# A change to a kernel

A Trainium2 kernel in raw Bass. Each change is traced through the code before it is run; then its result is given, and at the end why.

## The inputs

From the reference program:

~~~python
D_MODEL = 2048
BATCH = 1
SEQ = 256
DEPTH = 2
N_A_LAYERS = max(DEPTH // 2, 1)
N_B_LAYERS = DEPTH - N_A_LAYERS
SSM_EXPAND = 2
D_INNER = SSM_EXPAND * D_MODEL
SSM_HEAD_DIM = 64
SSM_HEADS = D_INNER // SSM_HEAD_DIM
SSM_GROUPS = 8
D_STATE = 128
D_CONV = 4
CHUNK = 128
GN = SSM_GROUPS * D_STATE
CONV_DIM = D_INNER + 2 * GN
D_IN_PROJ = D_INNER + CONV_DIM + SSM_HEADS
ATT_HEAD_DIM = 64
ATT_HEADS = D_MODEL // ATT_HEAD_DIM
KV_HEADS = 4
Q_PER_KV = ATT_HEADS // KV_HEADS
Q_WIDTH = ATT_HEADS * ATT_HEAD_DIM
KV_WIDTH = KV_HEADS * ATT_HEAD_DIM
WINDOW = 128
ROT_DIM = ATT_HEAD_DIM // 4
ROPE_THETA = 500000.0
ALPHA = (2.0 * DEPTH) ** 0.25
BETA = (8.0 * DEPTH) ** -0.25
EPS = 1e-5
DEPTH_2 = 1
N_MIXERS = 2
GRID_W = 64
NA_HEADS = 16
NA_HEAD_DIM = D_MODEL // NA_HEADS
WIN_H = 8
WIN_W = 16
ML_PROJ_FACTOR = 2
ML_INNER = ML_PROJ_FACTOR * D_MODEL
ML_HEADS = 4
ML_HEAD_DIM = ML_INNER // ML_HEADS
ML_QKV_BLOCK = 4
ML_CONV_K = 4
ML_CHUNK = 64
MLP_HIDDEN = 4 * D_MODEL
def setup_inputs(seed=0):
    out = dict(first_inputs(seed))
    for name, value in second_inputs(seed + 1).items():
        if name != "x":
            out[name + "_2"] = value
    return out
def setup_inputs(seed=0):
    import zlib
    import numpy as np
    out = dict(_drawn_inputs(seed))
    spreads = {}
    factors = {'a_conv_b': 5.252,
     'a_norm_w': 7.383,
     'kv_b': 8.0,
     'b_q_bias': 8.0,
     'b_sinks': 8.0,
     'norm_mix_2': 7.775,
     'norm_mlp_2': 9.415,
     'na_q_gain_2': 8.0,
     'na_k_gain_2': 8.0,
     'na_rel_bias_2': 2.903}
    for name, (base, spread) in spreads.items():
        noise = np.random.default_rng([zlib.crc32(name.encode()), seed]).standard_normal(out[name].shape)
        drawn = base * np.exp(spread * noise) if base else spread * noise
        out[name] = __import__('jax').numpy.asarray(drawn.astype(out[name].dtype))
    for name, factor in factors.items():
        out[name] = (out[name] * factor).astype(out[name].dtype)
    return out
~~~

## The kernel

This version passes the check below. Parts that the changes do not touch are left out, as marked.

~~~python
import numpy as np
import concourse.bass as bass
from concourse import mybir
from concourse.alu_op_type import AluOpType as ALU
from contextlib import ExitStack
F32 = mybir.dt.float32
F32R = mybir.dt.float32r
I32 = mybir.dt.int32
ACT = mybir.ActivationFunctionType
AX = mybir.AxisListType
P = 128
T = 256
# ... lines 13 to 18 left out
SPAN = 40
KEYS = 4 * SPAN
EDGE = 4 * (SPAN - 32)
MAGIC = 12582912.0
CST = {"ident": (0, 128), "causal": (128, 384), "swa": (512, 384), "invf": (896, 8)}
CST_N = 904
# ... lines 25 to 32 left out
    before = np.where(i[None, :] <= i[:, None], 0.0, NEG)
# ... lines 34 to 49 left out
def plan():
# ... lines 51 to 79 left out
    for half in range(2):
        woven(features("w1", 16 * half, "w_1"), features("w1", 16 * half + 1, "w_1"))
        for n in range(2, 16):
            slots.extend(features("w1", 16 * half + n, "w_1"))
        held_back(*[unit("w2", 4 * half + n, "w_2", 64 * half + 16 * n, 32, apart="end" if half and n == 3 else None) for n in range(4)])
    visits = []
    i = 0
    while i < len(slots):
# ... lines 88 to 99 left out
        elif units[u].apart == "start" and j == 0:
# ... lines 101 to 108 left out
        elif units[u].apart == "end" and j == n - NH:
# ... lines 110 to 113 left out
        elif j == n - 1:
# ... lines 115 to 119 left out
def marks(units, slots, visits):
    last = {}
    for v, (_, _, products) in enumerate(visits):
        for m, (i, k, t, p) in enumerate(products):
# ... lines 124 to 127 left out
    for n, at in enumerate(sorted(set(last.values()))):
        count[at] = n + 1
    for key, at in last.items():
# ... lines 131 to 143 left out
    def advance(orders, done, reach, limit=None):
# ... lines 145 to 159 left out
            high.append(("w", on["high"], None))
            on["high"] += 1
    for i in range(1, 4):
        advance(out[0], 0, i + 1)
    done = 0
    for orders, (i, limit, _) in zip(out, visits):
        done = min(i, done + 2)
        advance(orders, done, done + (NL if i > 3 else 5), limit)
    return out
UNITS, SLOTS, VISITS = plan()
MARK, USED, END, AT = marks(UNITS, SLOTS, VISITS)
FEED = feed(SLOTS, VISITS)
INDEX = {(x.stage, x.n): u for u, x in enumerate(UNITS)}
ORDER = [(g, n) for g in range(GROUPS) for n in ("B", "C", "x0", "x1", "x2", "x3", "z0", "z1", "z2", "z3")]
def ended(stage, n, half=1):
    return AT[INDEX[stage, n], half]
# ... lines 176 to 182 stand in the diff
TURNED = turned_tiles()
TURNED_AT = {(k, t): n + 1 for n, (ks, ts) in enumerate(TURNED) for k in ks for t in ts}
SEMS = ("act", "dve",
        "second", "high", "low", "weights", "x_high", "x_low",
        "par", "cst", "wd", "wd_high", "wd_low", "cwb",
        "ones", "dt_raw", "dt_in", "dt_e", "dt_al", "dt", "dt_t", "dt_tok", "da", "cum_ps", "cum_sb", "decs", "cum_out", "cum_in",
        "part", "sum", "ev", "conv", "tanh", "made", "cb_ps", "cb", "xc_ps", "xc", "dec", "mm", "y_ps", "ysum", "gated", "sq", "ssum", "ms", "rr", "rr_ps", "yn",
        "y_high", "y_low",
        "xres", "x1_out", "x1_in", "gb", "kvb", "res", "centred", "ln_ps", "ln_ev", "ln_high", "ln_low", "affine", "cols", "pos", "rope",
        "kv", "krows", "kt_ps", "kt", "qb0", "qb1", "qadd", "roped", "qt_ps", "qt", "sc_ps", "sm", "es", "e_es", "ex", "pn", "pt_ps", "pt", "o_ps", "ot",
        "gpart", "gsum", "g_tanh", "g_z", "g_high", "g_low",
        "squares", "r1", "r2", "v2", "zeros", "bias0", "bias1", "hsq", "hr", "hn", "kq_ps", "kq_t", "s2_ps", "s2", "nm2", "ex2", "pn2", "p2_ps", "p2", "edges", "o2_ps",
        "o_high", "o_low", "x3r", "x3_out", "x3_in", "x3_ps", "x3_high", "x3_low",
        "hpart", "hsum", "hsqr", "h_high", "h_low", "w2r", "out")
class Waits:
    def __init__(self, eng, own=None):
        self.eng, self.mine, self.seen, self.told = eng, own, {}, 0
    def wait_ge(self, sem, n):
        if self.seen.get(sem.name, 0) < n:
            self.eng.wait_ge(sem, n)
            self.seen[sem.name] = n
    def own(self, instruction):
        instruction.then_inc(self.mine, 1)
        self.told += 1
        return self.told
# ... lines 208 to 210 left out
    def at(self, visit, steps):
        self.work.append([visit, steps])
# ... lines 213 to 223 left out
def build(nc, a):
    ctx = ExitStack()
    with ctx:
        S = {name: ctx.enter_context(nc.semaphore("s_" + name)) for name in SEMS}
# ... lines 228 to 241 left out
        ps = ctx.enter_context(nc.psum_tensor("ps", [P, 8, 512], F32))
# ... lines 243 to 256 left out
        cst = keep("cst", [P, CST_N])
# ... lines 258 to 296 left out
        kt = Region(area.at, 4096)("kt", [P, 4, T])
# ... lines 298 to 305 left out
        ot = area("ot", [P, 16, T])
        qt = area("qt", [P, 2, 512])
        qT = area("qT", [P, 4, T])
        qb = area("qb", [P, 2, 512])
        sms = att("sms", [P, 8, 384])
        red = att("red", [P, 2, 5, 4, 2])
        pts = [att(f"pt{i}", [P, 384]) for i in range(2)] + [area(f"pt{i}", [P, 384]) for i in range(2, 4)]
        area = Region(REST, RESTN)
        bias = area("bias", [P, 2, 4, 2 * KEYS])
# ... lines 315 to 329 left out
        def C(name):
            o, n = CST[name]
            return cst[:, o:o + n]
# ... lines 333 to 337 left out
        ident = C("ident")
# ... lines 339 to 376 left out
        def halves(i):
            return [slice(0, 512), slice(512, 1024)] if i == 0 else [slice(0, 1024)]
        def high_at(i, k=1):
            return i + 2 if i or k else 1
        def in_reach(i):
            return sm2[:, i, :].rearrange("p (t z) -> p t z", t=2)
        def by_columns(z):
            return z.rearrange("p k (r c) -> p k c r", r=4)
        def in_columns(z):
            return z.rearrange("p k (c r) -> p k c r", r=4)
        def by_rows(z):
            return z.rearrange("p k (c r) -> p k r c", r=4)
        def in_rows(z):
            return z.rearrange("p k (r c) -> p k r c", r=4)
        def chunk(k):
# ... lines 392 to 401 stand in the diff
            both = ps[:, 6 + k % 4 // 2, :].rearrange("p (k t) -> p k t", k=2)
            hi, lo = (z[:, k:k + 2, :] for z in (ohi, olo))
            return both, hi, lo
        def sync_program(eng):
            w = Waits(eng)
            side = Side()
            def fetch(kind, i, n):
                if kind == "x":
                    k = slice(i, i + n)
                    eng.dma_start(xraw[:, k, :], a["xt"][:, k, :]).then_inc(s_x[chunk(i)], 16)
                    return
                c = halves(i)[n or 0]
                if i >= NL:
                    w.wait_ge(S["weights"], USED[i - NL])
                u, j = SLOTS[i]
# ... lines 417 to 425 left out
            for v, orders in enumerate(FEED):
                for order in orders[0]:
                    fetch(*order)
                if v == 4:
                    eng.dma_start(par[:, :], a["par"]).then_inc(S["par"], 16)
                    eng.dma_start(cst[:, :], a["cst"]).then_inc(S["cst"], 16)
# ... lines 432 to 435 left out
        def gpsimd_program(eng):
# ... lines 437 to 449 left out
            for n, name in enumerate(("ln_g", "ln_b")):
# ... lines 451 to 457 left out
            w.wait_ge(S["affine"], 8)
# ... lines 459 to 465 left out
            w.wait_ge(S["ot"], 8)
            for n, name in enumerate(("ln_g", "ln_b")):
# ... lines 468 to 470 left out
            for n in range(4):
                if n > 1:
                    w.wait_ge(S["s2"], 4 * (n - 2) + 4)
                eng.dma_start(bias[:, n % 2, :, :].rearrange("p h k -> p (h k)"), a["bias"][n, :, :]).then_inc(S[f"bias{n % 2}"], 16)
# ... lines 475 to 483 left out
        def scalar_program(eng):
# ... lines 485 to 487 left out
            def act(func, out, x, **kw):
                return eng.activation(out, x, func, **kw)
            def copy(out, x, **kw):
                return eng.activation(out, x, ACT.Copy, **kw)
            def high(kind, i, n):
                if kind == "x":
                    k = slice(i, i + n)
                    w.wait_ge(s_x[chunk(i)], 16)
                    copy(xhi[:, k, :], xraw[:, k, :]).then_inc(S["x_high"], 1)
# ... lines 497 to 501 left out
                copy(whi[:, i % NH, c], raw[:, i % NL, c]).then_inc(S["high"], 1)
            def time_steps():
                w.wait_ge(S["wd"], 16)
                copy(wdhl[:, :, 0, :], wd[:, :, :]).then_inc(S["wd_high"], 1)
# ... lines 506 to 510 left out
                act(ACT.Exp, e1, e1, scale=-1.0).then_inc(S["dt_e"], 1)
                w.wait_ge(S["par"], 16)
                act(ACT.Exp, al, R("alog", rows=64)).then_inc(S["dt_al"], 1)
            def copy_others(u, out, columns=False, rows=False):
# ... lines 515 to 517 left out
                if columns:
                    return copy(in_columns(out), by_columns(others))
                if rows:
                    return copy(in_rows(out), by_rows(others))
                return copy(out, others)
            def in_proj(n):
# ... lines 524 to 529 left out
                for b, (g, x) in enumerate(blocks_of[n]):
                    if x[0] == "z":
                        w.wait_ge(S["gated"], 4 * (g - 1) + int(x[1]) + 1)
                        copy(place(g, x), sums[:, n % 2, b, :], scale=0.5).then_inc(S["ev"], 1)
# ... lines 534 to 540 left out
                    act(ACT.Identity, place(g, x), sums[:, n % 2, b, :], bias=shift, scale=t[3]).then_inc(S["ev"], 1)
                yield 3
                for b, x in enumerate(blocks_of[n]):
# ... lines 544 to 547 left out
                    else:
                        act(ACT.Tanh, th[:, b, :], sums[:, n % 2, b, :], scale=0.5).then_inc(S["tanh"], 1)
            def scan(g):
                for h in range(8):
# ... lines 552 to 557 left out
                    for t in range(2):
                        q = own(act(ACT.Relu, arg[:, h % 2, t * P:t * P + P], c[:, t * P:t * P + P], bias=decs[:, t, H:H + 1], scale=-1.0))
                    w.wait_ge(S["mm"], H - 1)
                    act(ACT.Exp, dec[:, h % 2, P:T], c[:, P:T], bias=decs[:, 2, H:H + 1])
                    w.wait_ge(mine, q)
                    act(ACT.Exp, dec[:, h % 2, :].rearrange("p (b q) -> p b q", b=3)[:, 0:3:2, :],
                        arg[:, h % 2, :].rearrange("p (b q) -> p b q", b=2), scale=-1.0).then_inc(S["dec"], 1)
# ... lines 565 to 572 left out
                for j in range(4):
                    w.wait_ge(S["yn"], 4 * g + j + 1)
                    copy(yhi[:, 4 * g + j, :], y2[:, j, :]).then_inc(S["y_high"], 1)
            def turned(layer, n):
                at = 11 * layer + n
                ks, tiles = TURNED[n]
                width = P * len(tiles)
                buf, bank = lnt[:, at % 4, :], ps[:, 4 + at % 4, :]
                if layer == 0:
                    w.wait_ge(S["par"], 16)
                else:
                    w.wait_ge(S["cols"], 2)
                w.wait_ge(S["ln_low"], at - 3)
                w.wait_ge(S["ln_ps"], at + 1)
                for j, k in enumerate(ks):
                    scale, shift = (R("g0", k), R("b0", k)) if layer == 0 else (gm[:, k:k + 1], bm[:, k:k + 1])
                    last = act(ACT.Identity, buf[:, j * width:j * width + width], bank[:, j * width:j * width + width], scale=scale, bias=shift)
                last.then_inc(S["ln_ev"], 1)
                w.wait_ge(S["ln_ev"], at + 1)
                copy(xhi[:, ks[0]:ks[-1] + 1, tiles[0] * P:tiles[-1] * P + P],
                     buf[:, 0:width * len(ks)].rearrange("p (k t) -> p k t", k=len(ks))).then_inc(S["ln_high"], 1)
            def square(c):
                for t in range(2):
                    m = 2 * c + t
                    w.wait_ge(S["squares"], m)
                    act(ACT.Square, junk[:, :], res[:, t, 512 * (c % 4):512 * (c % 4) + 512], accum_out=sqs[:, t, c % 4:c % 4 + 1]).then_inc(S["squares"], 1)
            def layer_norm(layer):
                yield 4
                for n in range(3):
                    turned(layer, n)
                yield 3
                for n in (3, 5, 7, 9):
                    turned(layer, n)
                    turned(layer, n + 1)
                    yield 2
                if layer == 1:
                    yield 2
                    for c in range(4):
                        w.wait_ge(S["affine"], 8 + 2 * c + 2)
                        square(c)
                        yield
            def keys():
                yield 7
                for half in range(2):
                    w.wait_ge(S["kt_ps"], half + 1)
# ... lines 618 to 646 stand in the diff
                yield
                w.wait_ge(S["roped"], 5)
                w.wait_ge(S["g_low"], n - 1)
                copy_others(INDEX["gate", n], gate[:, n % 2, 0, :].rearrange("p (k t) -> p k t", k=2), columns=True).then_inc(S["gpart"], 1)
                yield 2
                w.wait_ge(S["gsum"], n + 1)
                act(ACT.Tanh, gate[:, n % 2, 1, :], gate[:, n % 2, 0, :], scale=0.5).then_inc(S["g_tanh"], 1)
                yield 2
                w.wait_ge(S["g_z"], n + 1)
                copy(ghi[:, 2 * n:2 * n + 2, :], gate[:, n % 2, 0, :].rearrange("p (k t) -> p k t", k=2)).then_inc(S["g_high"], 1)
            def values(n):
                u = INDEX["v2", n]
                w.wait_ge(S["r1"], 1)
                for t in range(2):
                    w.wait_ge(S["weights"], END[u, t])
                    act(ACT.Identity, v2[:, t, 512 * n:512 * n + 512], ps[:, banks(u)[t], :], scale=r1[:, t:t + 1]).then_inc(S["v2"], 1)
                yield
            def head_norm(m):
# ... lines 665 to 667 left out
                for t in range(2):
                    for h in range(4):
# ... lines 670 to 672 left out
                        act(ACT.Square, junk[:, 0:P], ps[:, banks(u)[t], h * P:h * P + P], accum_out=hs[:, c:c + 1]).then_inc(S["hsq"], 1)
# ... lines 674 to 676 left out
                for t in range(2):
                    for h in range(4):
                        c = 4 * t + h
                        act(ACT.Identity, kq[:, m % 2, t, h * P:h * P + P], ps[:, banks(u)[t], h * P:h * P + P], scale=hr[:, c:c + 1]).then_inc(S["hn"], 1)
                    yield 1 if t == 0 else 3
                w.wait_ge(S["s2_ps"], 4 * (m // 2))
                for half in range(2):
                    w.wait_ge(S["kq_ps"], 2 * m + half + 1)
                    o = ps[:, 4 + half, :]
                    if m % 2 == 0:
                        w.wait_ge(S["r1"], 3)
                        act(ACT.Identity, kT2[:, 2 * half:2 * half + 2, :], o.rearrange("p (j t) -> p j t", j=2), scale=gqk).then_inc(S["kq_t"], 1)
                    else:
                        copy(qT2[:, 2 * half:2 * half + 2, :], o.rearrange("p (j t) -> p j t", j=2)).then_inc(S["kq_t"], 1)
            def near(n):
                nm, ss, rd = (red2[:, n % 2, i, :] for i in range(3))
                yield 13
                w.wait_ge(S["nm2"], n + 1)
                for h in range(4):
                    x = in_reach((4 * n + h) % 5)
                    for t in range(2):
                        c = 2 * h + t
                        act(ACT.Exp, x[:, t], x[:, t], bias=nm[:, c:c + 1], accum_out=ss[:, c:c + 1]).then_inc(S["ex2"], 1)
                    if h == 1:
                        yield
                def turned_to(pr):
                    w.wait_ge(S["zeros"], 1)
                    w.wait_ge(S["o2_ps"], 4 * (n - 1) + 2 * pr + 2)
                    w.wait_ge(S["p2_ps"], 2 * n + pr + 1)
                    o = pt2[:, 2 * pr:2 * pr + 2, :]
                    x = ps[:, 4 + pr, :].rearrange("p (m k q) -> p m k q", m=2, k=2)
                    copy(o[:, :, 0:P], x[:, :, 0, :])
                    copy(o[:, :, 2 * KEYS - P:2 * KEYS], x[:, :, 1, :]).then_inc(S["p2"], 1)
                def part(m):
# ... lines 711 to 713 left out
                    copy(hi, both).then_inc(S["o_high"], 1)
# ... lines 715 to 722 left out
            def into_x(n):
                yield 3
                for half in range(2):
                    w.wait_ge(S["x3_ps"], 2 * n + half + 1)
                    for i in range(2):
                        k = 4 * n + 2 * half + i
                        act(ACT.Identity, xhi[:, k, :], ps[:, 4 + (2 * n + half) % 4, i * T:i * T + T], scale=R("mlp", k)).then_inc(S["x3_high"], 1)
# ... lines 730 to 733 left out
            def hidden(U):
                yield
                w.wait_ge(S["h_low"], U - 3)
                copy_others(INDEX["w1", U], rl[:, U % 4, :].rearrange("p (k t) -> p k t", k=2), rows=True).then_inc(S["hpart"], 1)
                yield 2
                if U >= 16:
                    w.wait_ge(S["weights"], END[INDEX["w2", 3], 1])
                k = 2 * (U % 16)
                w.wait_ge(S["hsqr"], U + 1)
                copy(hhi[:, k:k + 2, :], rl[:, U % 4, :].rearrange("p (k t) -> p k t", k=2)).then_inc(S["h_high"], 1)
            side.at(8, time_steps())
            for n in range(40):
                side.at(ended("in", n), in_proj(n))
            for g in range(GROUPS):
                side.at(scan_at(g) + 2, scan(g))
# ... lines 749 to 755 stand in the diff
                side.at(ended("gate", n), gates(n))
            side.at(ended("bo", 3, 0), layer_norm(1))
            for n in range(4):
                side.at(values_at(n), values(n))
            for n in range(4):
                side.at(ended("k2", n), head_norm(2 * n))
                side.at(ended("q2", n), head_norm(2 * n + 1))
                side.at(ended("q2", n), near(n))
            for n in range(4):
                side.at(ended("o", n), into_x(n))
            for U in range(32):
                side.at(ended("w1", U), hidden(U))
            for n in range(4):
                side.at(ended("w1", 4 + 2 * n) + 2, third_squares(n))
            for v, orders in enumerate(FEED):
# ... lines 771 to 774 left out
        def vector_program(eng):
# ... lines 776 to 778 left out
            def tt(op, out, x, y):
                return eng.tensor_tensor(out, x, y, op)
# ... lines 781 to 808 left out
            def time_steps():
# ... lines 810 to 812 left out
                x, e1, mx, d, s, s2, p, dt, ct = d64
# ... lines 814 to 819 left out
                ts(mx, x, 0.0, ALU.max)
# ... lines 821 to 841 left out
                stt(dt, p, 2.0, ALU.mult, mx, ALU.add).then_inc(S["dt"], 1)
# ... lines 843 to 857 left out
            def rope_tables():
                ang, k, kh, kl, r, h2, sn, cn = (rope_t[:, i, :] for i in range(8))
                w.wait_ge(S["pos"], 16)
                w.wait_ge(S["cst"], 16)
                q = own(eng.tensor_copy(posf, pos))
                w.wait_ge(mine, q)
                q = own(tt(ALU.mult, by_tok(ang), posf.unsqueeze(2).to_broadcast([P, 2, 8]), C("invf").unsqueeze(1).to_broadcast([P, 2, 8])))
# ... lines 865 to 934 left out
            def in_proj(n):
# ... lines 936 to 955 left out
                for b, x in enumerate(blocks_of[n]):
# ... lines 957 to 960 left out
            def scan(g):
                X = xs[g % 2]
                yield
                w.wait_ge(S["cst"], 16)
                w.wait_ge(S["cb_ps"], g + 1)
                w.wait_ge(S["mm"], 8 * g)
                tt(ALU.mult, cb[:, :], ps[:, 4, 0:384], C("causal")).then_inc(S["cb"], 1)
# ... lines 968 to 985 left out
                for j in range(4):
                    stt(y2[:, j, :], X[:, j, :], R("d", 4 * g + j), ALU.mult, ps[:, 4 + j // 2, (j % 2) * T:(j % 2) * T + T], ALU.add).then_inc(S["ysum"], 1)
# ... lines 988 to 1069 left out
            def layer_norm(layer):
# ... lines 1071 to 1096 left out
                for c in range(4):
# ... lines 1098 to 1104 left out
                    for t in range(2):
                        w.wait_ge(mine, qs[t])
                        tt(ALU.add, res[:, t, r], res[:, t, r], lngb[:, 1, r]).then_inc(S["affine"], 1)
                    yield
            def mean_square(part):
                w.wait_ge(S["squares"], part)
                q = own(eng.tensor_reduce(rms, sqs, AX.X, ALU.add))
# ... lines 1112 to 1142 left out
                yield
                w.wait_ge(S["kv"], 4)
                rope(krows[:, :, :, 0:64], 4)
                w.wait_ge(S["roped"], 1)
                eng.tensor_copy(krows[:, :, :, 64:128], krows[:, :, :, 0:64]).then_inc(S["krows"], 1)
            def queries(g):
                u = INDEX["q", g]
                yield
                w.wait_ge(S[f"qb{g % 2}"], 16 * (g // 2 + 1))
                w.wait_ge(S["qt_ps"], 2 * g)
                for t in range(2):
                    w.wait_ge(S["weights"], END[u, t])
                    tt(ALU.add, qt[:, t, :], ps[:, banks(u)[t], :], qb[:, g % 2, :]).then_inc(S["qadd"], 1)
                yield
                w.wait_ge(S["qadd"], 2 * g + 2)
                rope(qt[:, :, :].rearrange("p t (h d) -> p t h d", h=8), 8)
# ... lines 1159 to 1176 stand in the diff
                q = own(ts(nm, nm, -1.0, ALU.mult))
                w.wait_ge(mine, q)
                tt(ALU.add, es, sinks, nm).then_inc(S["es"], 1)
                yield 2
                for pr in range(2):
                    c = slice(2 * pr, 2 * pr + 2)
                    w.wait_ge(S["e_es"], Q + 1)
                    w.wait_ge(S["ex"], 8 * Q + 4 * pr + 4)
                    q = own(tt(ALU.add, rd[:, c, :], ss[:, c, :], es[:, c, :]))
                    w.wait_ge(mine, q)
                    q = own(eng.reciprocal(rd[:, c, :], rd[:, c, :]))
                    w.wait_ge(mine, q)
                    for i in (2 * pr, 2 * pr + 1):
# ... lines 1190 to 1196 stand in the diff
                w.wait_ge(S["gpart"], n + 1)
                add_parts(INDEX["gate", n], gz.rearrange("p (k t) -> p k t", k=2), columns=True).then_inc(S["gsum"], 1)
                yield 2
                w.wait_ge(S["gsum"], n + 1)
                w.wait_ge(S["g_tanh"], n + 1)
                q = own(stt(gz, gate[:, n % 2, 1, :], 1.0, ALU.add, gz, ALU.mult))
                w.wait_ge(mine, q)
                w.wait_ge(S["ot"], n + 1)
                stt(gz, gz, 0.5, ALU.mult, ot[:, k:k + 2, :].rearrange("p k t -> p (k t)"), ALU.mult).then_inc(S["g_z"], 1)
                yield 2
                w.wait_ge(S["g_high"], n + 1)
                tt(ALU.subtract, glo[:, k:k + 2, :], gz.rearrange("p (k t) -> p k t", k=2), ghi[:, k:k + 2, :].bitcast(F32)).then_inc(S["g_low"], 1)
            def second_norm_columns():
                mix = par[:, 304:320]
                w.wait_ge(S["par"], 16)
                tt(ALU.mult, gm, par[:, 372:388], mix).then_inc(S["cols"], 1)
                tt(ALU.mult, bm, par[:, 388:404], mix).then_inc(S["cols"], 1)
                yield
# ... lines 1215 to 1230 left out
            def near(n):
                nm, ss, rd = (red2[:, n % 2, i, :] for i in range(3))
                yield 11
                for h in range(4):
                    H = 4 * n + h
                    w.wait_ge(S[f"bias{n % 2}"], 16 * (n // 2 + 1))
# ... lines 1237 to 1239 left out
                    tt(ALU.add, sm2[:, H % 5, :], ps[:, 4 + h, 0:2 * KEYS], bias[:, n % 2, h, :]).then_inc(S["s2"], 1)
                    w.wait_ge(S["s2"], H + 1)
                    q = own(eng.tensor_reduce(nm[:, 2 * h:2 * h + 2], in_reach(H % 5), AX.X, ALU.max))
# ... lines 1243 to 1245 left out
                ts(nm, nm, -1.0, ALU.mult).then_inc(S["nm2"], 1)
                yield 3
                w.wait_ge(S["ex2"], 8 * n + 8)
                q = own(eng.reciprocal(rd, ss))
# ... lines 1250 to 1270 left out
            def into_x(n):
# ... lines 1272 to 1274 left out
                for t in range(2):
                    w.wait_ge(S["affine"], 8 + 2 * n + t + 1)
# ... lines 1277 to 1280 left out
                for half in range(2):
                    for i in range(2):
                        k = 4 * n + 2 * half + i
                        w.wait_ge(S["x3_high"], 4 * n + 2 * half + 2)
                        stt(xlo[:, k, :], ps[:, 4 + (2 * n + half) % 4, i * T:i * T + T], R("mlp", k), ALU.mult,
# ... lines 1286 to 1307 left out
                    w.wait_ge(S["weights"], END[u, t])
                    stt(res[:, t, c], ps[:, banks(u)[t], :], r2[:, t:t + 1], ALU.mult, res[:, t, c], ALU.add).then_inc(S["w2r"], 1)
                yield
            scaled = {}
            side.at(9, time_steps())
            side.at(19, rope_tables())
            for n in range(40):
                side.at(ended("in", n), in_proj(n))
            for g in range(GROUPS):
                side.at(scan_at(g), scan(g))
            for layer, stage in enumerate(("ao", "bo")):
                for n in range(3):
                    side.at(ended(stage, n), add_done(layer, n))
                side.at(ended(stage, 3, 0), layer_norm_first(layer))
                side.at(ended(stage, 3), layer_norm(layer))
# ... lines 1323 to 1333 stand in the diff
                side.at(ended("q2", n), head_norm(2 * n + 1))
                side.at(ended("q2", n), near(n))
            for n in range(4):
                side.at(ended("o", n), into_x(n))
            side.at(ended("w1", 11), scale_of_x3())
            for U in range(32):
                side.at(ended("w1", U), hidden(U))
            for n in range(8):
                if n < 7:
                    side.at(ended("w2", n), out_of(n, 0, 1))
                else:
                    for t in range(2):
                        side.at(ended("w2", n, t), out_of(n, t))
            for v, orders in enumerate(FEED):
                for order in orders[2]:
# ... lines 1349 to 1354 left out
        def tensor_program(eng):
            w = Waits(eng)
            side = Side()
            def mul(out, x, y, start=True, stop=True):
                return eng.matmul(out, x, y, start=start, stop=stop, skip_group_check=True)
            def flip(out, x):
                return eng.transpose(out, x, ident if x.shape[0] == P else cst[0:x.shape[0], 0:x.shape[0]])
            def wait_for_banks(u):
# ... lines 1363 to 1368 left out
                elif x.stage in ("ao", "bo"):
                    w.wait_ge(S["res"], 8 * (x.stage == "bo") + 2 * n + 2)
                elif x.stage == "kv":
                    w.wait_ge(S["kv"], 4)
                elif x.stage == "q":
                    w.wait_ge(S["qadd"], 2 * n + 2)
                elif x.stage == "gate":
                    w.wait_ge(S["gsum"], n + 1)
                elif x.stage == "v2":
                    w.wait_ge(S["v2"], 2 * n + 2)
                elif x.stage in ("k2", "q2"):
                    w.wait_ge(S["hn"], 16 * n + 8 + 8 * (x.stage == "q2"))
                elif x.stage == "o":
                    w.wait_ge(S["x3r"], 2 * n + 2)
                elif x.stage == "w1":
# ... lines 1384 to 1415 left out
            def product(v, m, i, k, x, p):
# ... lines 1417 to 1422 left out
                if unit.feat:
                    left = weight(i, k, p == 2)[:, x * P:x * P + P]
                    bank = ps[:, banks(u)[x], :]
                    if p == 3:
                        factor(unit, k, (0, 1), 0)
                        factor(unit, k, (0, 1), 1)
                        q = mul(bank, left, xhl[:, k, :, :].rearrange("p s t -> p (s t)"), start=k == 0, stop=False)
                    else:
                        right = factor(unit, k, (0, 1), p == 1)[:, k, :]
                        q = mul(bank[:, 0:T] if p == 0 else bank[:, T:2 * T], left, right, start=k == 0 and p == 0, stop=last)
                else:
                    left = factor(unit, k, (x,), p == 2)
                    right = weight(i, k, p == 1)
                    q = mul(ps[:, banks(u)[x], :], left[:, k, x * P:x * P + P], right, start=(u, x) not in opened, stop=last)
# ... lines 1437 to 1439 left out
            def time_steps():
                w.wait_ge(S["wd_low"], 1)
                w.wait_ge(S["x_low"], 5)
                for k in range(16):
                    mul(ps[:, 7, 0:T], wdhl[:, k, :, :].rearrange("p s h -> p (s h)"), xhi[:, k, :], start=k == 0, stop=False)
                    q = mul(ps[0:64, 7, 0:T], wdhl[:, k, 0, :], xlo[:, k, :], start=False, stop=k == 15)
# ... lines 1446 to 1448 left out
                w.wait_ge(S["cst"], 16)
                w.wait_ge(S["dt_raw"], 2)
                w.wait_ge(S["dt"], 2)
                for t in range(2):
                    flip(ps[:, 7, t * 64:t * 64 + 64], dt[:, t * P:t * P + P])
                flip(ps[:, 7, P:P + 64], acol[:, :]).then_inc(S["dt_t"], 1)
                yield 2
                tri = cst[:, 128:256]
                w.wait_ge(S["da"], 1)
                w.wait_ge(S["ones"], 1)
                for t in range(2):
                    mul(ps[0:64, 7, t * P:t * P + P], da_tok[:, t, :], tri)
                    mul(ps[:, 7, T + t * 64:T + t * 64 + 64], tri, da_tok[:, t, :])
                mul(ps[:, 7, T + 128:T + 192], ones[:, :], da_tok[:, 0, :]).then_inc(S["cum_ps"], 1)
            def scan(g):
                Bm, Cm, X = bc[g % 2][:, 0, :], bc[g % 2][:, 1, :], xs[g % 2]
                w.wait_ge(S["made"], made_at(g, "C"))
                w.wait_ge(S["ysum"], 4 * (g - 1) + 2)
                mul(ps[:, 4, 0:T], Bm[:, 0:P], Cm)
                mul(ps[:, 4, T:384], Bm[:, P:T], Cm[:, P:T]).then_inc(S["cb_ps"], 1)
                for t in range(2):
# ... lines 1470 to 1473 left out
                    for j in range(4):
                        w.wait_ge(S["made"], made_at(g, f"x{j}"))
                        q = flip(ps[:, 5 + t, j * P:j * P + P], X[:, j, t * P:t * P + P])
                    q.then_inc(S["xc_ps"], 1)
                yield 12
                for j in range(4):
# ... lines 1480 to 1483 left out
                    for i in range(2):
                        h = 2 * j + i
                        w.wait_ge(S["mm"], 8 * g + h + 1)
                        mul(ps[64 * i:64 * i + 64, 4 + j // 2, c:c + T], xc[:, 0, 64 * h:64 * h + 64], cum[:, h, 0:T], stop=False)
                    for i in range(2):
                        h = 2 * j + i
                        q = mul(ps[64 * i:64 * i + 64, 4 + j // 2, c + P:c + T], xc[:, 1, 64 * h:64 * h + 64], cum[:, h, T:384], start=False)
# ... lines 1491 to 1495 left out
                for t in range(2):
                    q = mul(ps[:, 7, T + t:T + t + 1], ssum[:, t * P:t * P + P], ones[:, 0:1])
# ... lines 1498 to 1500 left out
                for t in range(2):
                    q = flip(ps[:, 7, t * P:t * P + P], rr[:, t:t + 1].to_broadcast([P, P]))
                q.then_inc(S["rr_ps"], 1)
            centred_at = (1, 1, 2, 4, 4, 5, 5, 6, 6, 8, 8)
            def turned(layer, n):
                at = 11 * layer + n
                ks, tiles = TURNED[n]
                width = P * len(tiles)
                w.wait_ge(S["cst"], 16)
                w.wait_ge(S["ln_ev"], at - 3)
                w.wait_ge(S["centred"], 8 * layer + centred_at[n])
                for j, k in enumerate(ks):
                    for t in tiles:
                        c = j * width + (t - tiles[0]) * P
                        q = flip(ps[:, 4 + at % 4, c:c + P], res[:, t, k * P:k * P + P])
                q.then_inc(S["ln_ps"], 1)
            def layer_norm(layer):
                yield 4
                for n in range(3):
                    turned(layer, n)
                yield 3
                for n in (3, 5, 7, 9):
                    turned(layer, n)
                    turned(layer, n + 1)
                    yield 2
            def keys():
                yield 6
                w.wait_ge(S["ln_ev"], 11)
                w.wait_ge(S["krows"], 1)
                for half in range(2):
                    for i in range(2):
                        for t in range(2):
                            q = flip(ps[:, 4 + half, i * T + t * P:i * T + t * P + P], krows[:, t, 2 * half + i, :])
# ... lines 1534 to 1591 stand in the diff
                    q.then_inc(S["o_ps"], 1)
            def head_norm(m):
                n = m // 2
                yield 8
                w.wait_ge(S["hn"], 8 * m + 8)
                if m % 2 == 0:
                    w.wait_ge(S["s2"], 4 * (n - 1) + 2)
                elif n == 0:
                    w.wait_ge(S["kq_t"], 2)
                else:
                    w.wait_ge(S["p2"], 2 * n)
                for half in range(2):
                    for j in range(2):
                        for t in range(2):
                            q = flip(ps[:, 4 + half, j * T + t * P:j * T + t * P + P], kq[:, m % 2, t, (2 * half + j) * P:(2 * half + j) * P + P])
                    q.then_inc(S["kq_ps"], 1)
            def near(n):
                yield 10
                for h in range(4):
# ... lines 1611 to 1613 left out
                    for t in range(2):
                        q = mul(ps[:, 4 + h, t * KEYS:t * KEYS + KEYS], qT2[:, h, t * P:t * P + P], kT2[:, h, t * (T - KEYS):t * (T - KEYS) + KEYS])
# ... lines 1616 to 1619 left out
                for pr in range(2):
                    if n < 3:
                        w.wait_ge(S["kq_t"], 4 * n + 5 + pr)
                    else:
                        w.wait_ge(S["s2"], 4 * n + 2)
                    for m in (2 * pr, 2 * pr + 1):
                        H = 4 * n + m
                        w.wait_ge(S["pn2"], 2 * H + 2)
                        for t in range(2):
                            at = t * (KEYS + EDGE)
                            q = flip(ps[:, 4 + pr, (m % 2) * T + t * P:(m % 2) * T + t * P + P], sm2[:, H % 5, at:at + P])
                    q.then_inc(S["p2_ps"], 1)
                    yield
                for pr in range(2):
                    w.wait_ge(S["v2"], 2 * n + 2)
                    w.wait_ge(S["s2"], 4 * n + 3 + pr)
                    w.wait_ge(S["p2"], 2 * n + pr + 1)
                    for m in (2 * pr, 2 * pr + 1):
                        H = 4 * n + m
                        w.wait_ge(S["edges"], H + 1)
                        o = ps[:, 6 + pr, (m % 2) * T:(m % 2) * T + T]
                        mul(o[:, 0:KEYS], v2[:, 0, H * P:H * P + P], pt2[:, m, 0:KEYS], stop=False)
                        q = mul(o[:, T - KEYS:T], v2[:, 1, H * P:H * P + P], pt2[:, m, KEYS:2 * KEYS], start=False)
                        q.then_inc(S["o2_ps"], 1)
                    yield
            def into_x(n):
                yield 3
                w.wait_ge(S["x3r"], 2 * n + 2)
                for half in range(2):
                    w.wait_ge(S["x3_low"], 2 * (2 * n + half) - 6)
                    for i in range(2):
                        k = 4 * n + 2 * half + i
                        for t in range(2):
                            q = flip(ps[:, 4 + (2 * n + half) % 4, i * T + t * P:i * T + t * P + P], res[:, t, k * P:k * P + P])
                    q.then_inc(S["x3_ps"], 1)
            side.at(11, time_steps())
            for g in range(GROUPS):
                side.at(scan_at(g), scan(g))
# ... lines 1658 to 1664 stand in the diff
            for n in range(4):
                side.at(ended("k2", n), head_norm(2 * n))
                side.at(ended("q2", n), head_norm(2 * n + 1))
                side.at(ended("q2", n), near(n))
            for n in range(4):
                side.at(ended("o", n), into_x(n))
            for v, (_, _, products) in enumerate(VISITS):
                for m, (i, k, x, p) in enumerate(products):
                    product(v, m, i, k, x, p)
                side.turn(v)
            side.rest(len(VISITS) - 1)
        block = ctx.enter_context(nc.Block())
        @block.sync
        def _(eng):
            sync_program(eng)
# ... lines 1680 to 1700 left out
def lay_out(x, positions, ln_g, ln_b, a_w_in, a_conv_w, a_conv_b, a_dt_bias, a_log, a_d, a_norm_w, a_w_out, kv_w, kv_b, b_w_in, b_q_bias, b_sinks, b_w_out,
# ... lines 1702 to 1714 left out
    d["cst"] = constants()
# ... lines 1716 to 1751 left out
    d["bias"] = neighbours(np.asarray(na_rel_bias_2)[0])
    return d
def neighbours(rel):
    col = np.arange(64)
    start = np.clip(col - 8, 0, 48)
    half, c, row, key_c, key_row = np.meshgrid(np.arange(2), np.arange(32), np.arange(4), np.arange(SPAN), np.arange(4), indexing="ij")
    c, key_c = c + 32 * half, key_c + 24 * half
# ... lines 1759 to 1773 left out
~~~

## The check

Each version is built for the chip and then run in the instruction-level simulator with its race detector on. The run must end, and the outputs must be finite and agree with the reference within bounds. A version can fail by a data race, a semaphore race, a deadlock, NaN or inf, wrong values, a read of memory that it has not written, or a refusal by the build. The simulator fills memory that was never written with NaN and refuses most reads of bytes that still belong to an earlier tile.

## Change 1, to the kernel above

~~~diff
--- before.py
+++ after.py
@@ -176,7 +176,7 @@
 def scan_at(g):
     return ended("in", ORDER.index((g, "x3")) // 2) + (8 if g else 11)
 def quad_at(Q):
-    return ended("q", 0) + 6 + 4 * Q
+    return ended("q", 0) + 6 + 5 * Q
 def turned_tiles():
     return [((0, 1), (0,)), ((2, 3), (0,)), ((4, 5, 6, 7), (0,)), ((0, 1), (1,)), ((2, 3), (1,)), ((4, 5), (1,)), ((6, 7), (1,)),
             ((8, 9), (0, 1)), ((10, 11), (0, 1)), ((12, 13), (0, 1)), ((14, 15), (0, 1))]
@@ -392,10 +392,8 @@
             return 1 + k // 4 if k else 0
         def quad_spans():
             return (0, slice(0, P)), (1, slice(P, 384))
-        def score_bank(Q, i):
-            return (6 + Q % 2, 5)[i % 2]
-        def quad_bank(Q, i):
-            return (6 + Q % 2, 5, 4, 6 + (Q + 1) % 2)[i]
+        def quad_bank(i):
+            return 4 + i
         def values_at(n):
             return ended("v2", n) + 1 if n else ended("bo", 3) + 18
         def parts_of_o(k):
@@ -618,29 +616,30 @@
                     copy(kt[:, 2 * half:2 * half + 2, :], ps[:, 4 + half, :].rearrange("p (h t) -> p h t", h=2)).then_inc(S["kt"], 1)
                     yield
             def queries(g):
-                yield 5
                 w.wait_ge(S["sc_ps"], 8 * g)
-                for half, bank in enumerate((7, 5)):
+                for half in range(2):
                     w.wait_ge(S["qt_ps"], 2 * g + half + 1)
-                    copy(qT[:, 2 * half:2 * half + 2, :], ps[:, bank, :].rearrange("p (j t) -> p j t", j=2), scale=0.125).then_inc(S["qt"], 1)
+                    copy(qT[:, 2 * half:2 * half + 2, :], ps[:, 4 + half, :].rearrange("p (j t) -> p j t", j=2), scale=0.125).then_inc(S["qt"], 1)
+                yield
             def quad(Q):
                 mx, nm, es, ss, rd = (red[:, Q % 2, i, :, :] for i in range(5))
-                yield 3
+                yield 4
                 w.wait_ge(S["es"], Q + 1)
                 act(ACT.Exp, es, es).then_inc(S["e_es"], 1)
-                for pr in range(2):
-                    for i in (2 * pr, 2 * pr + 1):
-                        for t, r in quad_spans():
-                            x = sms[:, (4 * Q + i) % 8, r]
-                            act(ACT.Exp, x, x, bias=nm[:, i, t:t + 1], accum_out=ss[:, i, t:t + 1]).then_inc(S["ex"], 1)
-                    yield 1 if pr == 0 else 4
+                for i in range(4):
+                    for t, r in quad_spans():
+                        x = sms[:, (4 * Q + i) % 8, r]
+                        act(ACT.Exp, x, x, bias=nm[:, i, t:t + 1], accum_out=ss[:, i, t:t + 1]).then_inc(S["ex"], 1)
+                    if i in (1, 2):
+                        yield
+                yield 2
                 for pr in range(2):
                     for i in (2 * pr, 2 * pr + 1):
                         H = 4 * Q + i
                         w.wait_ge(S["o_ps"], 2 * (Q - 1) + pr + 1)
                         w.wait_ge(S["pt_ps"], H + 1)
-                        copy(pts[H % 4][:, :], ps[:, quad_bank(Q, i), 0:384]).then_inc(S["pt"], 1)
-                    yield 1 if pr == 0 else 2
+                        copy(pts[H % 4][:, :], ps[:, quad_bank(i), 0:384]).then_inc(S["pt"], 1)
+                    yield
                 w.wait_ge(S["o_ps"], 2 * Q + 2)
                 copy(in_columns(ot[:, 2 * Q:2 * Q + 2, :]), by_columns(ps[:, 4, :].rearrange("p (k t) -> p k t", k=2))).then_inc(S["ot"], 1)
             def gates(n):
@@ -749,7 +748,7 @@
             side.at(ended("ao", 3, 0), layer_norm(0))
             side.at(ended("kv", 0), keys())
             for g in range(4):
-                side.at(ended("q", g), queries(g))
+                side.at(quad_at(2 * g) - 1, queries(g))
             for Q in range(8):
                 side.at(quad_at(Q), quad(Q))
             for n in range(8):
@@ -1159,18 +1158,19 @@
             def quad(Q):
                 mx, nm, es, ss, rd = (red[:, Q % 2, i, :, :] for i in range(5))
                 sinks = kvb[:, 512 + 4 * Q:516 + 4 * Q].unsqueeze(2).to_broadcast([P, 4, 2])
-                for pr in range(2):
-                    yield
-                    for i in (2 * pr, 2 * pr + 1):
-                        H = 4 * Q + i
-                        w.wait_ge(S["cst"], 16)
-                        w.wait_ge(S["affine"], 8)
+                for i in range(4):
+                    if i != 1:
+                        yield
+                    H = 4 * Q + i
+                    w.wait_ge(S["cst"], 16)
+                    w.wait_ge(S["affine"], 8)
+                    if H > 7:
                         w.wait_ge(S["pt_ps"], H - 7)
-                        w.wait_ge(S["sc_ps"], H + 1)
-                        tt(ALU.add, sms[:, H % 8, :], ps[:, score_bank(Q, i), 0:384], C("swa")).then_inc(S["sm"], 1)
-                        w.wait_ge(S["sm"], H + 1)
-                        for t, r in quad_spans():
-                            q = own(eng.tensor_reduce(mx[:, i, t:t + 1], sms[:, H % 8, r], AX.X, ALU.max))
+                    w.wait_ge(S["sc_ps"], H + 1)
+                    tt(ALU.add, sms[:, H % 8, :], ps[:, quad_bank(i), 0:384], C("swa")).then_inc(S["sm"], 1)
+                    w.wait_ge(S["sm"], H + 1)
+                    for t, r in quad_spans():
+                        q = own(eng.tensor_reduce(mx[:, i, t:t + 1], sms[:, H % 8, r], AX.X, ALU.max))
                 w.wait_ge(mine, q)
                 q = own(tt(ALU.max, nm, mx, sinks))
                 w.wait_ge(mine, q)
@@ -1190,7 +1190,7 @@
                         for t, r in quad_spans():
                             x = sms[:, (4 * Q + i) % 8, r]
                             ts(x, x, rd[:, i, t:t + 1], ALU.mult).then_inc(S["pn"], 1)
-                    yield
+                    yield 2
             def gates(n):
                 k, gz = 2 * n, gate[:, n % 2, 0, :]
                 yield 2
@@ -1323,11 +1323,11 @@
             side.at(ended("kv", 0), keys())
             for g in range(4):
                 side.at(ended("q", g), queries(g))
-            for Q in reversed(range(8)):
+            for Q in range(8):
                 side.at(quad_at(Q), quad(Q))
             for n in range(8):
                 side.at(ended("gate", n), gates(n))
-            side.at(quad_at(7) + 12, second_norm_columns())
+            side.at(quad_at(7) + 5, second_norm_columns())
             side.at(ended("bo", 3) + 17, scale_of_x2())
             for n in range(4):
                 side.at(ended("k2", n), head_norm(2 * n))
@@ -1534,58 +1534,48 @@
                     q.then_inc(S["kt_ps"], 1)
                     yield
             def queries(g):
-                yield 4
                 w.wait_ge(S["roped"], g + 2)
                 if g == 0:
                     w.wait_ge(S["kt"], 2)
                 else:
-                    w.wait_ge(S["sm"], 8 * g)
-                for half, bank in enumerate((7, 5)):
+                    w.wait_ge(S["pt"], 8 * g - 6)
+                for half in range(2):
                     for j in range(2):
                         for t in range(2):
-                            q = flip(ps[:, bank, j * T + t * P:j * T + t * P + P], qt[:, t, (2 * half + j) * P:(2 * half + j) * P + P])
+                            q = flip(ps[:, 4 + half, j * T + t * P:j * T + t * P + P], qt[:, t, (2 * half + j) * P:(2 * half + j) * P + P])
                     q.then_inc(S["qt_ps"], 1)
+                yield
             def quad(Q):
                 g = Q // 2
                 w.wait_ge(S["kt"], 2)
                 w.wait_ge(S["qt"], 2 * g + 2)
+                if Q > 1:
+                    w.wait_ge(S["pt"], 4 * Q - 4)
+                    w.wait_ge(S["ot"], Q - 1)
                 for pr in range(2):
-                    if pr == 0:
-                        w.wait_ge(S["pt"], 4 * (Q - 2) + 2)
-                        w.wait_ge(S["sm"], 4 * Q)
-                    else:
-                        w.wait_ge(S["sm"], 4 * Q + 2)
                     h = 2 * (Q % 2) + pr
                     for t, n in ((0, P), (1, T)):
                         for i in range(2):
                             r = slice(64 * i, 64 * i + 64)
-                            q = mul(ps[:, score_bank(Q, i), t * P:t * P + n], qT[r, h, t * P:t * P + P], kt[r, g, 0:n])
+                            q = mul(ps[:, quad_bank(2 * pr + i), t * P:t * P + n], qT[r, h, t * P:t * P + P], kt[r, g, 0:n])
                             if t == 1:
                                 q.then_inc(S["sc_ps"], 1)
-                    yield 1 if pr == 0 else 4
-                def turned(i):
+                yield 7
+                for i in range(4):
                     H = 4 * Q + i
-                    w.wait_ge(S["pn"], 2 * H + 2)
+                    w.wait_ge(S["pn"], 8 * Q + 4 + 4 * (i // 2))
+                    w.wait_ge(S["sm"], min(H + 5, 32))
                     for j in range(3):
-                        q = flip(ps[:, quad_bank(Q, i), j * P:j * P + P], sms[:, H % 8, j * P:j * P + P])
+                        q = flip(ps[:, quad_bank(i), j * P:j * P + P], sms[:, H % 8, j * P:j * P + P])
                     q.then_inc(S["pt_ps"], 1)
-                w.wait_ge(S["pt"], 4 * Q)
-                turned(0)
-                yield 2
-                w.wait_ge(S["sm"], min(4 * Q + 8, 32))
+                    if i % 2:
+                        yield
                 if Q % 2 == 0 and Q < 6:
                     w.wait_ge(S["qt"], Q + 4)
-                turned(1)
-                yield
-                w.wait_ge(S["ot"], Q)
-                turned(2)
-                turned(3)
-                yield 2
                 for pr in range(2):
-                    w.wait_ge(S["pt"], 4 * Q + 3)
+                    w.wait_ge(S["pt"], 4 * Q + 4)
                     for i in (2 * pr, 2 * pr + 1):
                         H = 4 * Q + i
-                        w.wait_ge(S["pt"], H + 1)
                         o = ps[64 * (i % 2):64 * (i % 2) + 64, 4, pr * T:pr * T + T]
                         mul(o, vt[:, 0, g * 64:g * 64 + 64], pts[H % 4][:, 0:T], stop=False)
                         q = mul(o[:, P:T], vt[:, 1, g * 64:g * 64 + 64], pts[H % 4][:, T:384], start=False)
@@ -1658,7 +1648,7 @@
             side.at(ended("ao", 3, 0), layer_norm(0))
             side.at(ended("kv", 0), keys())
             for g in range(4):
-                side.at(ended("q", g), queries(g))
+                side.at(quad_at(2 * g) - 2, queries(g))
             for Q in range(8):
                 side.at(quad_at(Q), quad(Q))
             side.at(ended("bo", 3, 0), layer_norm(1))
~~~

### Trace

1. Hunks, in order.
- `quad_at`: the spacing goes from 4 to 5 visits.
- `score_bank` and the rotating `quad_bank(Q, i)` become `quad_bank(i) = 4 + i`, so banks 4..7 serve both scores and transposes. The output `o` stays in bank 4.
- Scalar `queries`: banks 4 and 5, one half per visit, started at `quad_at(2g)-1`. Scalar `quad`: new yields.
- Vector `quad`: heads 0 and 1 in one step, then one head per step, `if H > 7`, `yield 2` between the pairs; forward Q order; `second_norm_columns` at `quad_at(7)+5`.
- Tensor `queries`: at `quad_at(2g)-2`, waits on `pt`. Tensor `quad`: scores, `yield 7`, transposes, output, with new waits on `pt`, `ot`, `sm`, `pn`.

2. Timetable, with quad(Q) starting at q.
- Tensor: scores at q; heads 0,1 transposed at q+7, heads 2,3 at q+8; output from q+9.
- Vector: heads 0,1 at q+1, head 2 at q+2, head 3 and `es` at q+3, `pn` for the first pair at q+5 and for the second at q+7.
- Scalar: `ex` for heads 0,1 at q+4, head 2 at q+5, head 3 at q+6, `pt` copies at q+8 and q+9, `ot` at q+10.
- Quad Q+1 scores at q+5, before the transposes of Q.

3. Do the scores of Q+1 overwrite unread scores of Q? For a middle trip, Q=3: scores(4) wait `pt >= 12` and `ot >= 3`. Earlier in tensor order, transposes(2) waited `sm >= min(H+5, 32)` with H=8..11, that is 13..16. Quad 3's scores are `sm` 13..16, so all four banks were read. This closes for scores(2) through scores(7).

4. First trips. scores(0): banks 4 and 5 held the query transposes, and `qt >= 2` closes them. scores(1) skips `if Q > 1` and has only `kt >= 2` and `qt >= 2`, both already met. The `sm` reads of quad 0 stand on vector at q+1..q+3, and scores(1) come at q+5. No printed side wait orders them. The main products between q and q+5 also need weight parts that vector writes (`FEED`, orders[2]) in its own in-order stream. Whether these cover the reads depends on how far ahead the feed runs, and those lines (145 to 159, 1417 to 1422) are left out. The two-visit distance stays an open point.

5. Do transposes of Q overwrite something? Head i enters bank 4+i, last holding the score of head 4(Q+1)+i. The wait `sm >= H+5` closes it for Q=0 (5..8) and Q=6 (29..32). Bank 4 also held `o(Q-1)`. For Q<7, scores(Q+1) earlier waited `ot >= Q`, which closes it.

6. Last trip, Q=7: no scores(8) exist. Head 0 waits `pn >= 60` and `sm >= 32`. `pn` 60 needs `ex >= 60`, issued by scalar at quad_at(7)+4, while `ot(6)` is issued at quad_at(6)+10 = quad_at(7)+5. Thus no side wait places the bank 4 copy before the transpose at quad_at(7)+7. The scalar engine also makes `high` weight parts for tensor between those visits; the count is in unseen lines. This is a second open point of the same kind, again two visits apart.

7. Do transposes read finished probabilities? `pn` rises twice per head, 8 per quad. Heads 0,1 wait 8Q+4 and heads 2,3 wait 8Q+8: for Q=0, 4 and 8; for Q=7, 60 and 64. This closes.

8. `sms` slots: H%8, rewritten by head H after `pt_ps >= H-7`, so H=8 needs `pt_ps` 1, the transpose of head 0. `pts`: H%4, rewritten after `o_ps >= 2(Q-1)+pr+1`. `o_ps` rises once per pair (`q.then_inc(S["o_ps"], 1)`), so Q=1 pr 0 needs 1. Closed.

9. `queries(1)` on tensor sits at quad_at(0)+8 and waits `pt >= 2`; banks 4 and 5 then held transposes of heads 0 and 1, just copied. g=2 waits 10 and g=3 waits 18, the first pairs of quads 2 and 4. The qT overwrite on scalar waits `sc_ps >= 8g`, so both earlier quads have been scored. `o(0)` then waits `qt >= 4`, which frees bank 4; `o(2)` waits 6 and `o(4)` waits 8. Closed.

10. Is there a cycle there? Tensor q+8 needs `pt` 2 from scalar q+8, which needs `pt_ps` 2 from tensor q+7, which needs vector up to q+6 (`sm` 6). Scalar at q+9 needs `qt_ps` 3 from tensor q+8. Tensor q+9 needs `qt` 4 from scalar q+10 and `pt` 4 from scalar q+9. Scalar's `ot` at q+10 waits `o_ps`; queries are registered before quads, so the second `qt` copy comes first if `Side` keeps list order (its lines are left out). No cycle on that order.

11. Do later quads block other users? Vector `gates(n)` waits `ot >= n+1` at ended("gate", n)+4. `copy_others` for gates follows `roped >= 5`, so gates come after all q units. A q unit of 2048×512 fills eight 1024-wide slots and a gate unit four. With roughly one visit per slot, counted from ended("q", 0), the gate wait stands near 32+4n and the vector work for `ot(n)` finishes near 14+5n. For n=7 that is 60 against 49. No deadlock appears, although the exact visit lines are left out.

12. `qt` reuse on vector waits `qt_ps >= 2g`. queries(1) wants 2, made at visit 4 on that scale, against visit 9; queries(2) wants 4, made near 14, against 17; queries(3) wants 6, made near 24, against 25. All ahead.

13. Output accumulation. Each `o` block starts a fresh group, then adds into `o[:, P:T]` with `start=False`. The four groups occupy two 64-partition halves and two column halves of bank 4. The Trainium skill says a first matmul clears written bits over its bank and its quadrants. The pair pr=1 starts after pr=0 is complete, and the halves i=0 and i=1 lie in different quadrants, so no open group is cleared.

14. Operands: tensor writes PSUM, scalar and vector read it, and no Pool access appears. Scalar `act` in place on `sms` keeps its shapes. `red` slot Q%2 is reused ten visits later, after rd's last use at q+7. `second_norm_columns` waits `par`, and its products are guarded by `cols >= 2`. Legal.

15. Weighing. Steady state is closed by `sm`, `pt`, `ot`, `pn` and `qt`. The riskiest accesses are scores(1) over `sm(0)` and head 0 of quad 7 over `ot(6)`. Neither has a direct wait, each is two visits apart, and each can be ordered only through the weight feed, whose lines are unseen. The rest holds, so the forecast leans to a pass, with a data race on bank 4..7 as the clear alternative.

Verdict before the run: it passes the check (chance of passing: 56 in 100).

### Result

The version failed with a data race.

~~~text
PsumBankConflict: PSUM bank conflict (core 0): PE WRITE(ps) and the earlier DVE READ(ps) both use PSUM bank 6, partitions 0-31, and nothing orders them: the earlier instruction is DVE instruction #1026 and engine PE is only synchronized with DVE instructions through #1025.
Prior Instruction I-7726 : DVE TensorTensor wait:S[s_sc_ps]>=3 out=[dt.float32@sms_106_set+768:[[3072, 128], [1, 384]]] in=[dt.float32@ps_set+3072:[[4096, 128], [1, 384]], dt.float32@cst_53_set+512:[[904, 128], [1, 384]]] op=AluOpType.add  update:S[s_sm]++1
Current Instruction I-15009 :  PE Matmult out=[dt.float32@ps_set+3072:[[4096, 128], [1, 128]]] in=[dt.float32@kt_95_set:[[1024, 64], [1, 128]], dt.float32@qT_104_set+768:[[1024, 64], [1, 128]]] start_tensor_calc=True stop_tensor_calc=True tile_size=(64, 128) tile_position=(0, 0) 
~~~

## Trying a fix

Step 4 found this: prior `wait:S[s_sc_ps]>=3` is quad 0 head 2 reading bank 6; current PE, `qT` offset 768 (h=3), is `scores(1)`. Vector #1026 lies past PE's #1025. Missing: `sm >= 4*Q`. Step 6's same slip needs `ot >= Q`.

~~~diff
--- before.py
+++ after.py
@@ -1548,4 +1548,5 @@
             def quad(Q):
                 g = Q // 2
+                w.wait_ge(S["sm"], 4 * Q)
                 w.wait_ge(S["kt"], 2)
                 w.wait_ge(S["qt"], 2 * g + 2)
@@ -1562,4 +1563,5 @@
                                 q.then_inc(S["sc_ps"], 1)
                 yield 7
+                w.wait_ge(S["ot"], Q)
                 for i in range(4):
                     H = 4 * Q + i
~~~

`sm >= 4` puts all four reads of quad 0 before `scores(1)`; later quads have already waited for more. `ot >= 7` puts the copy of `ot(6)` before quad 7 turns head 0 into bank 4. Both counts are raised at least two visits earlier, by vector at q+1 to q+3 and scalar at q+5, so a cycle is unlikely. The remaining risk is a fault in unprinted lines, such as an earlier user of banks 6 and 7, or a gate wait, that this race hid. Chance of passing: 85 in 100.

The patched version passed the check.

The pass confirms that the two waits together clear the check; it does not test the `ot` wait alone, and the patched version was not run on a chip. The patch cures the race. "already waited for more" is false: the transposes of quad Q - 2 end at 4Q, exactly as much. Before each pair, `sm >= 4 * Q - 2 + 2 * pr` would also do. The single wait gives up starting quad 1's first pair after two reads.

## Why change 1 failed

The rule that decides the case comes from the message and from the Trainium skill on PSUM: engines must be kept apart per bank and quadrant, and a collision there raises an error and corrupts reads. Before the change, `w.wait_ge(S["sm"], 4 * Q)` and `w.wait_ge(S["sm"], 4 * Q + 2)` stood in front of the score pairs.

On a chip the add could read wrong scores if the two overlap; no chip run shows it.

The trace in hindsight. Step 15 leaned to a pass because the accesses are "two visits apart" and might be ordered through the weight feed. Visits only place instructions in each engine's own stream; they order nothing between engines. No step showed that tensor awaited a weight part that vector made after head 2's add. The removed lines gave the warning: the old code waited on `sm` for both pairs of every quad, and the new code gives Q = 1 nothing in their place.

Step 6's second open point, bank 4 at quad 7, had no direct wait either. The old code held `w.wait_ge(S["ot"], Q)` before `turned(2)`, and the patched version puts that wait before all transposes; no run shows that the missing wait alone fails.

Step 1 is wrong that scalar `queries` does one half per visit: its `yield` stands after the `for half` loop, so both halves are copied in one visit. Step 10 is wrong in the same way: the second `qt` copy of `queries(1)` stands at q+9, not q+10. Neither slip bears on the race.

To carry over. When a change reuses PSUM banks for consecutive rounds, check the first and last rounds for an order after the previous reader, by a direct wait or by a chain of waits, especially where later rounds get that wait from an earlier round that the first one lacks. Distance in the schedule is no order between engines.
